# A change to a kernel

A Trainium2 kernel in raw Bass. Each change is traced through the code before it is run; then its result is given, and at the end why.

## The inputs

From the reference program:

~~~python
D_MODEL = 1024
BATCH = 1
SEQ = 512
DEPTH = 2
GRID_W = 64
CTX_LEN = 256
N_MIXERS = 2
N_CONV_LAYERS = (DEPTH + 1) // 2
N_ATTN_LAYERS = DEPTH // 2
CONV_WIDTH = 31
HEAD_DIM = 64
N_HEADS = D_MODEL // HEAD_DIM
N_KV_HEADS = N_HEADS // 4
GQA_GROUP = N_HEADS // N_KV_HEADS
QKV_DIM = (N_HEADS + 2 * N_KV_HEADS) * HEAD_DIM
WINDOW = 128
BLOCK = 128
ROPE_BASE = 10000.0
D_FF = 2816
FFN_CONV_WIDTH = 3
EPS = 1e-6
NEG = -1e30
DEPTH_2 = 1
MIX_WIDTH = D_MODEL
ATTN_HEADS = 6
ATTN_KV_HEADS = 2
ATTN_GROUP = ATTN_HEADS // ATTN_KV_HEADS
ATTN_WIDTH = ATTN_HEADS * HEAD_DIM
ATTN_KV_WIDTH = ATTN_KV_HEADS * HEAD_DIM
BLOCK_Q = 128
N_BUCKETS = 32
MAX_EXACT = N_BUCKETS // 2
MAX_DISTANCE = WINDOW
RWKV_HEADS = 6
RWKV_HEAD_DIM = 64
RWKV_WIDTH = RWKV_HEADS * RWKV_HEAD_DIM
D_DECAY_LORA = 32
D_AAA_LORA = 32
D_MV_LORA = 16
D_GATE_LORA = 64
RWKV_SHIFT_COLS = 3 * RWKV_WIDTH + D_DECAY_LORA + D_AAA_LORA + D_GATE_LORA
MEM_TOKENS = 256
MEM_HEADS = 4
CONV_WIDTH_2 = 3
def setup_inputs(seed=0):
    out = dict(first_inputs(seed))
    for name, value in second_inputs(seed + 1).items():
        if name != "x":
            out[name + "_2"] = value
    return out
def setup_inputs(seed=0):
    import zlib
    import numpy as np
    out = dict(_drawn_inputs(seed))
    spreads = {}
    factors = {'norm1_g': 3.09,
     'conv_b_pw1': 8.0,
     'conv_b_dw': 4.605,
     'conv_ln_g': 2.749,
     'conv_ln_b': 7.936,
     'conv_b_pw2': 4.519,
     'attn_sink': 64.0,
     'ffn_b_dw': 4.151,
     'attn_q_norm_2': 5.678,
     'attn_k_norm_2': 5.225,
     'attn_sinks_2': 41.488,
     'rwkv_w2_2': 8.394,
     'rwkv_k_k_2': 26.946,
     'rwkv_ln_b_2': 33.91,
     'mem_norm_g_2': 6.989,
     'mem_q_norm_2': 8.0,
     'mem_k_norm_2': 8.0,
     'conv_b_2': 11.91,
     'rel_bias_2': 4.381,
     'rwkv_a2_2': 3.026,
     'rwkv_k_a_2': 4.545,
     'rwkv_ln_w_2': 6.387,
     'ffn_norm_g_2': 2.743}
    for name, (base, spread) in spreads.items():
        noise = np.random.default_rng([zlib.crc32(name.encode()), seed]).standard_normal(out[name].shape)
        drawn = base * np.exp(spread * noise) if base else spread * noise
        out[name] = jnp.asarray(drawn.astype(out[name].dtype))
    for name, factor in factors.items():
        out[name] = (out[name] * factor).astype(out[name].dtype)
    return out
~~~

## The kernel

This version passes the check below. Parts that the changes do not touch are left out, as marked.

~~~python
from contextlib import ExitStack
import concourse.bass as bass
from concourse import mybir
import numpy as np
P = 128
D = 1024
KD = D // P
SEQ = 512
CTX = 256
TOK = SEQ + CTX
DFF = 2816
FT = DFF // P
HALF = FT // 2
HD = 64
TAPS = 31
PAD = TAPS // 2
# ... lines 17 to 22 stand in the diff
KAPPA = float(np.exp(-0.5))
NEG = -1e30
F32 = mybir.dt.float32
F32R = mybir.dt.float32r
U32 = mybir.dt.uint32
ALU = mybir.AluOpType
ACT = mybir.ActivationFunctionType
# ... lines 30 to 32 left out
def done(n):
    return n + LEAD
PARAM_ROWS = [
    ("c", 8), ("c_ctx", 8), ("ada_b", 96), ("norm1_g", 16), ("norm2_g", 16), ("final_g", 8),
    ("conv_b_pw1", 16), ("conv_w_dw", 8 * TAPS), ("conv_b_dw", 8), ("conv_ln_g", 8), ("conv_ln_b", 8),
# ... lines 38 to 43 left out
COL, _n = {}, 0
for _name, _rows in PARAM_ROWS:
    COL[_name] = _n
# ... lines 47 to 49 left out
STREAMS = [("pw1", 16, 8), ("pw2", 8, 8)]
# ... lines 51 to 58 left out
Q0, ROWS_OF, _q = {}, {}, 0
ROWS_AT = []
for _name, _chunks, _rows in STREAMS:
    Q0[_name], ROWS_OF[_name] = _q, _rows
# ... lines 63 to 66 left out
ADA_FIRST = 2 * D // 256
# ... lines 68 to 93 left out
    before = np.where(k >= q, 0.0, NEG).astype(np.float32)
    after = np.where(k <= q, 0.0, NEG).astype(np.float32)
# ... lines 96 to 120 left out
class Program:
    def __init__(self, nc, ctx, A):
# ... lines 123 to 129 left out
        def at(name, offset, shape, dt=F32):
            return nc.alloc_sbuf_tensor_at(name, [P] + shape, dt, offset=offset)
# ... lines 132 to 151 left out
        self.prm = at("prm", region(PT * P * 4), [PT * P])
# ... lines 153 to 172 left out
        self.mod_rows = at("mod_rows", self.mod_rows_at, [4 * 256])
# ... lines 174 to 183 left out
        self.mod_t = at("mod_t", r_s + 6 * ln, [2, P])
# ... lines 185 to 194 left out
        self.g2_lo = at("g2_lo", r_x + HALF * SEQ * 4, [HALF, SEQ], F32R)
        self.vw = SEQ + CTX + 4 * PAD
        r_tail = r_g + KD * (self.vw + TOK) * 4
        ada_tail = at("ada_tail", r_tail, [2, KD, 256])
        assert r_tail + 2 * KD * 256 * 4 <= r_g + 2 * HALF * TOK * 4
        ada_x = at("ada_x", r_x, [6, KD, 256])
# ... lines 201 to 206 stand in the diff
        self.pt = at("pt", r_pc + 2 * TOK * 4, [PT_RING, TOK])
        assert r_pc + (2 + PT_RING) * TOK * 4 <= r_g + KD * self.vw * 4
        self.cv = at("cv", r_g + KD * self.vw * 4, [KD, TOK])
        o = r_g
        def nxt(name, shape, dt=F32):
            nonlocal o
# ... lines 213 to 251 left out
        self.bias = nxt("bias", [6, 2 * P], F32R)
# ... lines 253 to 288 left out
        self.at = at
        self.ps = ctx.enter_context(nc.psum_tensor("ps", [P, 4096], F32))
    def sem(self, name, counting=True):
        return self.ctx.enter_context(self.nc.semaphore(name))
    def pair(self, n, lo=0, hi=TOK):
        return self.ps[:, n * 1024 + lo:n * 1024 + hi]
# ... lines 295 to 312 left out
def build_in(nc, ctx, A, out, stop):
    M = Program(nc, ctx, A)
    sem = M.sem
    ident, ones, head1 = M.kb[:, 0:P], M.kb[:, P:2 * P], M.kb[:, 2 * P:3 * P]
# ... lines 317 to 320 left out
    s_ada = [sem(f"s_ada{i}", False) for i in range(ADA_FIRST)]
# ... lines 322 to 327 left out
    hi_ready = sem("hi_ready")
    lo_ready = sem("lo_ready")
    tile_done = sem("tile_done")
    evac = sem("evac")
    ada_used = sem("ada_used")
# ... lines 333 to 335 left out
    sc_ready = sem("sc_ready")
    mod_rows = sem("mod_rows")
    mod_t = sem("mod_t")
    mod_ready = sem("mod_ready")
    sq_ready = sem("sq_ready")
    sq_used = sem("sq_used")
    stat_ready = sem("stat_ready")
    rms_ready = sem("rms_ready")
    rstd_ready = sem("rstd_ready")
    t_ready = sem("t_ready")
    y_ready = sem("y_ready")
    x_ready = sem("x_ready")
    h_ready = sem("h_ready")
    half_tile = sem("half_tile")
    half_h = sem("half_h")
    half_stat = sem("half_stat")
    half_sd = sem("half_sd")
    half_rt = sem("half_rt")
    half_back = sem("half_back")
    half_t = sem("half_t")
    half_y = sem("half_y")
    half_x = sem("half_x")
    rest_r = sem("rest_r")
    rest_t = sem("rest_t")
    rest_y = sem("rest_y")
    gate_ready = sem("gate_ready")
    v_ready = sem("v_ready")
    tap_done = sem("tap_done")
    pool_tap = sem("pool_tap")
    tap_prod = sem("tap_prod")
    cv_ready = sem("cv_ready")
# ... lines 367 to 372 stand in the diff
    mu_ready = sem("mu_ready")
    mid_ready = sem("mid_ready")
    taps_ready = sem("taps_ready")
    silu_ready = sem("silu_ready")
    prod_ready = sem("prod_ready")
    ghi_ready = sem("ghi_ready")
    g_ready = sem("g_ready")
    f_res = sem("f_res")
    rope_r = sem("rope_r")
    rope_c = sem("rope_c")
    turn_t = sem("turn_t")
    turn_c = sem("turn_c")
    att_s = sem("att_s")
# ... lines 386 to 388 left out
    att_t = sem("att_t")
    att_ea = sem("att_ea")
    att_ed = sem("att_ed")
    att_o = sem("att_o")
# ... lines 393 to 399 left out
    H_STAGE = ["start", "pw2", "down00", "down01", "wo", "down10", "down11", "w_out",
               "down20", "down21"]
    H = {s: 8 * (i + 1) for i, s in enumerate(H_STAGE)}
    order = ["start", "ada", "n10", "pw1", "ln", "pw2", "n20", "ffn0", "n11", "qkv", "attn", "wo",
# ... lines 404 to 406 left out
    streams_of = {"pw1": ["pw1"], "pw2": ["pw2"], "qkv": ["qkv"], "wo": ["wo"],
# ... lines 408 to 414 left out
    w_src = {"pw1": rows(A["conv_w_pw1"][0], 8), "pw2": rows(A["conv_w_pw2"][0], 8),
# ... lines 416 to 432 left out
    def load_stream(sp, name):
# ... lines 434 to 449 left out
        for i in range(4 * full, n):
            if name == "qkv" and i == 2:
                sp.wait_ge(tile_done, done(Q0["qkv"]))
# ... lines 453 to 456 left out
    def low_stream(pool, name, first=0, last=None):
        K, q0 = ROWS_OF[name], Q0[name]
        n, full = N_CHUNKS[name], N_CHUNKS[name] // 4
        def one(it, u):
            slot = (q0 + u) % 2
            pool.wait_ge(hi_ready, done(q0 + 4 * it + u + 1))
# ... lines 463 to 477 left out
    def low_rest(pool, name):
        K, q0 = ROWS_OF[name], Q0[name]
        for it, u in peeled_chunks(pool, N_CHUNKS[name]):
# ... lines 481 to 483 left out
            pool.wait_ge(hi_ready, done(q0 + 4 * it + u + 1))
            pool.tensor_tensor(M.w_lo[:, slot, 0:K * P], M.raw[:, slot, 0:K * P],
                               M.w_hi[:, slot, 0:K * P].bitcast(F32), ALU.subtract).then_inc(lo_ready, 1)
    def high(act, name, it, u):
# ... lines 488 to 497 left out
        act.wait_ge(tile_done, done(q0 + 4 * it + u + 1))
        act.activation(M.w_hi[:, slot, 0:K * P], M.raw[:, slot, 0:K * P], ACT.Copy).then_inc(hi_ready, 1)
    def high_first(act):
        for q in range(min(2, q_end)):
            act.wait_ge(s_raw[q], 16)
            act.activation(M.w_hi[:, q, 0:ROWS_AT[q] * P], M.raw[:, q, 0:ROWS_AT[q] * P], ACT.Copy)\
                .then_inc(hi_ready, 1)
# ... lines 505 to 510 left out
    def tile_products(pe, name, u, t0, tn, k, at=None, ends=None):
        K, q0 = ROWS_OF[name], Q0[name]
        slot, pair = (q0 + u) % 2, PW1_PAIR[u] if name == "pw1" else (q0 + u) % 4
# ... lines 514 to 516 left out
        at = t0 if at is None else at
# ... lines 518 to 522 left out
    def chunk_start(pe, name, it, u):
        q0 = Q0[name]
        pe.wait_ge(lo_ready, done(q0 + 4 * it + u + 1))
        if name == "pw1" and u % 2 == 0:
            pe.wait_ge(gate_ready, done(2 * it + u // 2))
        else:
            pe.wait_ge(evac, done(q0 + 4 * it + u - 3))
    def products(pe, name, it, u, segs, from_g=0):
        chunk_start(pe, name, it, u)
        for n, (t0, tn) in enumerate(segs):
# ... lines 533 to 536 left out
        mm.then_inc(tile_done, 1)
    LAG = 3
    def first_two(pe, name, segs, norm, between=None):
        for step in range(KD + LAG):
            for u, k in ((0, step), (1, step - LAG)):
# ... lines 542 to 551 left out
                if k == KD - 1:
                    mm.then_inc(tile_done, 1)
# ... lines 554 to 556 left out
    def first_two_halves(pe, name, norm, count):
        i, ni = NN[norm], SPLIT.index(norm)
        for part, (t0, t1) in enumerate(PARTS[norm][:count]):
            for step in range(KD + HALF_LAG):
# ... lines 561 to 564 left out
                for u, k in ((0, step), (1, step - HALF_LAG)):
# ... lines 566 to 574 left out
                    if k == KD - 1 and part == count - 1:
                        mm.then_inc(tile_done, 1)
    def last_two_halves(pe, name):
        norm = EARLY[name]
        at = {"pw2": (2, 7), "down01": (0, 5), "wo": (0, 5)}[name]
        for m, part in ((6, 0), (7, 0), (6, 1), (7, 1)):
# ... lines 581 to 589 left out
            mm.then_inc(tile_done if part else half_tile, 1)
# ... lines 591 to 602 left out
    def first_two_down(pe, name, segs, from_g):
        for u, ks in ((0, range(0, HALF - 1)), (1, range(0, 5)), (0, (HALF - 1,)), (1, range(5, HALF))):
# ... lines 605 to 611 left out
            if ks[-1] == HALF - 1:
                mm.then_inc(tile_done, 1)
# ... lines 614 to 659 left out
    REST = 40
# ... lines 661 to 663 left out
    def ada_load(sp, n):
        layer, column = (0, ADA_FIRST + n) if n < 12 else (1, n - 12) if n < 36 else (0, ADA_FIRST + 12 + n - 36)
        sp.wait_ge(ada_used, done(ADA_FIRST + n - 3))
        sp.dma_start(M.ada_ring[n % 4], ada_src[:, layer, :, column * 256:(column + 1) * 256])\
            .then_inc(s_ring[n % 4], 16)
    def pw1_sp(sp):
# ... lines 670 to 678 left out
        def pair(n):
            for t in (2 * n, 2 * n + 1):
                if t < REST:
                    ada_load(sp, t)
# ... lines 683 to 685 left out
        sp.wait_ge(ada_used, done(ADA_FIRST))
# ... lines 687 to 722 left out
    def start_act(act):
# ... lines 724 to 726 left out
        for n, bank in enumerate(PRM_BANKS):
# ... lines 728 to 733 left out
        act.activation(M.sc32[:, :, 0:2].rearrange("p k s -> p s k"),
                       M.prm[:, COL["c"]:COL["c"] + 16].rearrange("p (s k) -> p s k", s=2), ACT.Silu)\
            .then_inc(sc_ready, 1)
# ... lines 737 to 740 left out
    def ada_products(pe, weights, n):
        g = n // 4
        if n % 4 == 0 and g >= 2:
            pe.wait_ge(mod_rows, done(g - 1))
        at = mods_at(g) + n % 4 // 2 * P
# ... lines 746 to 750 left out
        mm.then_inc(ada_used, 2)
    def ada_pe(pe):
        pe.wait_ge(sc_ready, done(1))
        for n in range(0, ADA_FIRST, 2):
            if n == ADA_FIRST - 2:
# ... lines 756 to 759 left out
        pe.wait_ge(mod_rows, done(2))
        for n in range(4):
            mm = pe.transpose(M.pair(2, n * P, (n + 1) * P), M.mod_rows[:, n * P:(n + 1) * P], ident)
        mm.then_inc(mod_t, 1)
    MOD_REST = 96 - 16
    def turn_mods_pe(pe):
        pe.wait_ge(mod_rows, done(MOD_GROUPS))
        pe.wait_ge(s_modt, 32)
        for s in (0, 1):
            mm = pe.transpose(M.pair(3, s * MOD_REST, (s + 1) * MOD_REST), M.mod_t[0:MOD_REST, s, :],
                              ident[0:MOD_REST, 0:MOD_REST])
        mm.then_inc(mod_t, 1)
    def written(g):
        return g // 4 - (g % 4 < 2)
    def group_act(act, g, layer, column):
        act.wait_ge(ada_used, done(4 * g + 4))
        if g >= 4 and written(g):
            act.wait_ge(s_mod[g % 4], 64 * written(g))
        rows_ = M.mod_rows[:, g % 4 * 256:(g % 4 + 1) * 256]
        act.activation(rows_, M.ps[:, mods_at(g):mods_at(g) + 256], ACT.Copy).then_inc(mod_rows, 1)
        if g < 2:
            return
        act.wait_ge(mod_rows, done(g + 1))
        at = layer * 6 * D + column
# ... lines 784 to 787 left out
    def mods_back_act(act):
        for i in range(4):
            act.wait_ge(s_mod[i], 64 * written(MOD_GROUPS + i))
        act.wait_ge(v_ready, done(7))
        for s in (0, 1):
            act.dma_start(M.mod_t[0:MOD_REST, s, :],
                          mod_dram[s:s + 1, 16 * P:96 * P].rearrange("o (m p) -> (o m) p", p=P)).then_inc(s_modt, 16)
    def taps_pe(pe, j):
        pe.wait_ge(v_ready, done(j + 1))
        pe.wait_ge(diag_ready, done(j + 1))
        for tap in range(PE_TAPS):
            for t0, t1, at in ((0, SEQ, VLAT), (SEQ, TOK, VCTX)):
                mm = pe.matmul(M.pair(j % 2, t0, t1), M.diag[j % 2][tap],
# ... lines 801 to 806 stand in the diff
                pe.wait_ge(s_ring[t % 4], 16 * (t // 4 + 1))
            ada_products(pe, M.ada_ring[2 * n % 4:2 * n % 4 + 2], ADA_FIRST + 2 * n)
        def chunk(i):
            products(pe, "pw1", i // 4, i % 4, BOTH)
        first, second, third = pairs_of(0)
        first_two(pe, "pw1", BOTH, "n10")
# ... lines 813 to 817 left out
        for j in range(1, 8):
            first, *others = pairs_of(j)
            chunk(2 * j + 1)
            ada(first)
            if j < 7:
                chunk(2 * j + 2)
# ... lines 824 to 830 stand in the diff
    def norm_gains(dve, l, w):
        m0 = 48 * l + 8 * (1 + 3 * w)
        for s in (0, 1):
            c = COL[("norm1_g", "norm2_g")[w]] + 8 * l
            dve.scalar_tensor_tensor(out=M.scg[:, l, w, s, :], in0=M.mods[:, m0:m0 + 8, s], scalar=1.0,
                                     in1=M.prm[:, c:c + 8], op0=ALU.add, op1=ALU.mult)
    def ada_dve(dve):
        dve.wait_ge(mod_t, done(1))
# ... lines 839 to 842 left out
    def ada_rest_dve(dve):
        dve.wait_ge(mod_t, done(2))
        add_mods(dve, 16, 96, lambda s: M.pair(3, s * MOD_REST, (s + 1) * MOD_REST))
        dve.drain()
        dve.tensor_tensor(M.fmg[:, :], M.prm[:, COL["final_g"]:COL["final_g"] + KD],
                          M.prm[:, COL["mix_norm_g_2"]:COL["mix_norm_g_2"] + KD], ALU.mult)
        for l, w in ((0, 1), (1, 0), (1, 1)):
            norm_gains(dve, l, w)
        for s in (0, 1):
            c = COL["conv_b_pw2"]
            dve.tensor_tensor(M.b2g1[:, s, :], M.mods[:, 16:24, s], M.prm[:, c:c + 8], ALU.mult)
# ... lines 854 to 861 left out
    NORM_Q = {"n10": 0, "ln": Q0["pw2"], "n20": Q0["up00"], "n11": Q0["qkv"], "n21": Q0["up10"]}
    NORM_H = {"n20": "pw2", "n11": "down01", "n21": "wo"}
# ... lines 864 to 875 left out
    mem_t = sem("mem_t")
    def norm_pair(name):
        return 1 if name == "n10" else (NORM_Q[name] + 2) % 4
    def norm_pe(pe, name):
        i, pair, w = NN[name], norm_pair(name), NORM_W[name]
        pe.wait_ge(evac, done(NORM_Q[name]))
        pe.wait_ge(sq_used, done(7 * i + 7))
        for t0, tn in (BOTH if w == TOK else LAT):
            mm = pe.matmul(M.pair(pair, t0, t0 + tn), ones, M.n_t[:, 0, t0:t0 + tn], start=True, stop=True)
        mm.then_inc(stat_ready, 1)
# ... lines 886 to 894 left out
        t0, t1 = PARTS[norm][part]
# ... lines 896 to 906 left out
    def square_act(act, name, n):
        before = sums_before(name)
        t0, t1 = piece_cols(name, n)
# ... lines 910 to 924 left out
        act.activation(dst, src, ACT.Square).then_inc(sq_ready, 1)
    def add_square_dve(dve, name, n):
        if n == 0:
            return
        t0, t1 = piece_cols(name, n)
        dve.wait_ge(sq_ready, done(squares_before(name) + n + 1))
        if n > 1:
            dve.wait_ge(sq_used, done(sums_before(name) + n - 1))
        dve.tensor_tensor(M.n_t[:, 0, t0:t1], M.n_sq[:, n % 2, t0:t1], M.n_t[:, 0, t0:t1], ALU.add).then_inc(sq_used, 1)
    def half_sums(pe, norm, part):
        t0, t1 = PARTS[norm][part]
        nb, q = (t1 - t0) // P, NORM_Q[norm]
        pe.wait_ge(sq_used, done(sums_before(norm) + (7, 9)[part]))
        pe.wait_ge(evac, done(q - 3 + part))
# ... lines 939 to 942 left out
        mm.then_inc(half_stat, 1)
    def half_row(norm, part, which):
        t0, t1 = PARTS[norm][part]
        return M.gate[0:(t1 - t0) // P, which, SEQ + part * P:SEQ + (part + 1) * P]
    def half_root_act(act, norm, part):
        t0, t1 = PARTS[norm][part]
        nb, q = (t1 - t0) // P, NORM_Q[norm]
        act.wait_ge(half_stat, done(2 * SPLIT.index(norm) + part + 1))
        act.activation(half_row(norm, part, 1), M.pair((q + part) % 4, SEQ, SEQ + P)[0:nb, :], ACT.Sqrt, scale=1.0 / D,
                       bias=M.one[0:nb, 0:1]).then_inc(half_sd, 1)
    def half_root_dve(dve, norm, part):
        dve.wait_ge(half_sd, done(2 * SPLIT.index(norm) + part + 1))
        dve.reciprocal(half_row(norm, part, 0), half_row(norm, part, 1)).then_inc(half_rt, 1)
    def half_roots(pe, norm, part):
        t0, t1 = PARTS[norm][part]
        nb = (t1 - t0) // P
        at = part_cols(norm, part)[0]
# ... lines 960 to 962 left out
        else:
            pe.wait_ge(evac, done(NORM_Q[norm] - 1))
# ... lines 965 to 967 left out
        mm.then_inc(half_back, 1)
    def half_ps(norm, k):
        t0, t1 = PARTS[norm][0]
# ... lines 971 to 973 left out
    def half_times_dve(dve, norm, k):
        t0, t1 = PARTS[norm][0]
        ni = SPLIT.index(norm)
        a, b = part_cols(norm, 0)
        if k == 0:
            dve.wait_ge(half_back, done(2 * ni + 1))
# ... lines 980 to 984 left out
    def half_low_dve(dve, norm, k):
        t0, t1 = PARTS[norm][0]
        ni = SPLIT.index(norm)
        dve.wait_ge(half_y, done(8 * ni + k + 1))
        dve.scalar_tensor_tensor(out=M.x_lo[:, k, t0:t1], in0=half_ps(norm, k), scalar=half_scale(norm, 0, k)[1],
                                 in1=M.x_hi[:, k, t0:t1].bitcast(F32), op0=ALU.add, op1=ALU.subtract).then_inc(half_x, 1)
    def half_high_act(act, norm, k):
        t0, t1 = PARTS[norm][0]
        act.wait_ge(half_t, done(8 * SPLIT.index(norm) + k + 1))
        act.activation(M.x_hi[:, k, t0:t1], half_ps(norm, k), ACT.Identity, scale=1.0,
                       bias=half_scale(norm, 0, k)[1]).then_inc(half_y, 1)
    def rest_root(norm):
        t0, t1 = PARTS[norm][1]
        return M.n_t[:, 1, t0:t1]
    def rest_tile(norm, k):
        t0, t1 = PARTS[norm][1]
        return M.n_y[:, k % 2, 0:t1 - t0]
    def rest_root_act(act, norm):
        act.wait_ge(half_back, done(2 * SPLIT.index(norm) + 2))
        a, b = part_cols(norm, 1)
        act.activation(rest_root(norm), M.pair(norm_pair(norm), a, b), ACT.Copy).then_inc(rest_r, 1)
    def rest_high_act(act, norm, k):
        t0, t1 = PARTS[norm][1]
# ... lines 1008 to 1010 left out
        scale, shift = half_scale(norm, 1, k)
        act.activation(M.n_y[:, k % 2, t0:t1], rest_tile(norm, k), ACT.Identity, scale=scale, bias=shift)
        act.drain()
        act.activation(M.x_hi[:, k, t0:t1], M.n_y[:, k % 2, t0:t1], ACT.Copy).then_inc(rest_y, 1)
    def rest_pool(pool, norm):
        t0, t1 = PARTS[norm][1]
        ni = SPLIT.index(norm)
        def low(k):
            pool.wait_ge(rest_y, done(8 * ni + k + 1))
            pool.tensor_tensor(M.x_lo[:, k, t0:t1], M.n_y[:, k % 2, t0:t1], M.x_hi[:, k, t0:t1].bitcast(F32),
                               ALU.subtract).then_inc(x_ready, 1)
        pool.wait_ge(rest_r, done(ni + 1))
# ... lines 1023 to 1075 left out
    def early_act(act, stream, m):
        if stream in EARLY and m:
            square_act(act, EARLY[stream], m - 1)
        if stream == "down11":
            if m < KD:
                act.wait_ge(mem_t, done(m + 1))
# ... lines 1082 to 1105 left out
    mix_stat, mix_t, mix_sd = sem("mix_stat"), sem("mix_t"), sem("mix_sd")
    ffn2_stat, ffn2_sd = sem("ffn2_stat"), sem("ffn2_sd")
    scaled = sem("scaled")
    def parts_act(act, X, k):
        t0, t1 = X.cols
# ... lines 1111 to 1116 left out
        elif k == 0:
            act.wait_ge(tile_done, done(Q0["down11"]))
            act.wait_ge(g_ready, done(HALF * 4))
        act.activation(X.hi[:, k, :], M.h[:, k, t0:t1], ACT.Identity, scale=X.gain(k), bias=0.0).then_inc(X.high, 1)
# ... lines 1121 to 1127 left out
        t0, t1 = X.cols
# ... lines 1129 to 1145 left out
    def memo_stats_pe(pe):
        pe.wait_ge(MEMO.sum, done(7))
        pe.wait_ge(evac, done(Q0["mem_kv"] - 1))
        pe.matmul(memo_ps(), ones, M.n_t[:, 0, SEQ:TOK], start=True, stop=True).then_inc(mix_stat, 1)
    def mix_stats_pe(pe):
        pe.wait_ge(MIX.sum, done(7))
        pe.wait_ge(mix_sd, done(1))
        pe.wait_ge(evac, done(Q0["w_in"]))
        pe.matmul(odd(2), ones, M.n_t[:, 0, 0:SEQ], start=True, stop=True)
        pe.matmul(odd(3), ones, M.n_t[:, 1, 0:SEQ], start=True, stop=True).then_inc(mix_stat, 1)
    def memo_stats_act(act):
        act.wait_ge(mix_stat, done(1))
        act.activation(M.rm[:, :], memo_ps(), ACT.Sqrt, scale=1.0 / D, bias=eps_col).then_inc(mix_sd, 1)
    def mix_stats_act(act):
        act.wait_ge(mix_t, done(1))
        act.activation(M.rt0[:, :], M.rt0[:, :], ACT.Sqrt, scale=1.0 / D, bias=eps2_col).then_inc(mix_sd, 1)
        act.activation(M.r1[:, :], odd(2), ACT.Sqrt, scale=1.0 / D, bias=eps_col).then_inc(mix_sd, 1)
# ... lines 1163 to 1166 left out
    def mix_stats_dve(dve):
        dve.wait_ge(mix_stat, done(2))
        dve.tensor_scalar(M.rt0[:, :], odd(2), EPS, None, ALU.mult)
        dve.drain()
        dve.tensor_tensor(M.rt0[:, :], odd(3), M.rt0[:, :], ALU.add).then_inc(mix_t, 1)
# ... lines 1172 to 1174 left out
    def ffn2_stats_pe(pe):
        pe.wait_ge(FFN2.sum, done(7))
        pe.matmul(odd_bank("up20", 2), ones, M.n_t[:, 0, 0:SEQ], start=True, stop=True).then_inc(ffn2_stat, 1)
    def ffn2_stats_act(act):
        act.wait_ge(ffn2_stat, done(1))
        act.activation(M.rt[:, :], odd_bank("up20", 2), ACT.Sqrt, scale=1.0 / D, bias=eps_col).then_inc(ffn2_sd, 1)
# ... lines 1181 to 1184 left out
    def norm_act(act, name):
        i, pair, w = NN[name], norm_pair(name), NORM_W[name]
# ... lines 1187 to 1190 left out
        else:
# ... lines 1192 to 1194 left out
            act.wait_ge(stat_ready, done(i + 1))
            act.activation(M.n_y[:, 0, 0:w], M.pair(pair, 0, w), ACT.Sqrt, scale=1.0 / D, bias=eps_col)\
                .then_inc(rms_ready, 1)
# ... lines 1198 to 1202 left out
        for k in range(KD):
# ... lines 1204 to 1210 left out
            for s, t0, t1 in norm_segs(name):
                scale, shift = scale_of(name, k, s)
                ins = act.activation(dst[:, t0:t1], M.n_t[:, k % 2, t0:t1], fn, scale=scale, bias=shift)
            act.drain()
            act.activation(M.x_hi[:, k, 0:w], M.n_y[:, k % 2, 0:w], ACT.Copy).then_inc(y_ready, 1)
    def norm_dve(dve, name):
        i, pair, w = NN[name], norm_pair(name), NORM_W[name]
        if name == "ln":
            ln_root_dve(dve)
        else:
# ... lines 1221 to 1223 left out
            dve.wait_ge(rms_ready, done(i + (i < 2)))
# ... lines 1225 to 1228 left out
        def low(k):
            dve.wait_ge(y_ready, done(8 * i + k + 1))
# ... lines 1231 to 1238 left out
    def prime(eng, sems):
        for s_ in sems:
            eng.drain().then_inc(s_, LEAD)
# ... lines 1242 to 1251 left out
    out_t = sem("out_t")
    out_c = sem("out_c")
    h_count = {"start": "start", "ada": "start", "n10": "start", "pw1": "start", "ln": "start", "pw2": "pw2",
               "n20": "pw2", "ffn0": "down01", "n11": "down01", "qkv": "down01", "attn": "down01", "wo": "wo",
               "n21": "wo", "ffn1": "down11", "final": "down11", "mix": "down11", "w_in": "down11",
               "mixers": "down11", "w_out": "w_out", "ffn2_norm": "w_out", "ffn2": "down21"}
    def finish_pe(pe):
        pe.wait_ge(h_ready, done(H[h_count[order[-1]]]))
        pe.wait_ge(evac, done(q_end))
        pe.wait_ge(x_ready, done(8 * sum(st in NN for st in order)))
        for t in range(SEQ // P):
            for k in range(KD):
                mm = pe.transpose(M.pair(t, k * P, (k + 1) * P), M.h[:, k, t * P:(t + 1) * P], ident)
            mm.then_inc(out_t, 1)
    def finish_dve(dve):
        for t in range(SEQ // P):
            dve.wait_ge(out_t, done(t + 1))
# ... lines 1269 to 1274 left out
    M.rows_out_t = rows_out
# ... lines 1276 to 1279 left out
    VLAT, VCTX = PAD, SEQ + 3 * PAD
    DVE_TAPS = TAPS - PE_TAPS - POOL_TAPS
    NEXT_AT = 12
    def pw1_dve(dve):
        q0 = Q0["pw1"]
        cw = COL["conv_w_dw"]
        def gated(j):
            dve.wait_ge(tile_done, done(q0 + 2 * j + 2))
            dve.wait_ge(gate_ready, done(j + 1))
            for t0, t1, at in ((0, SEQ, VLAT), (SEQ, TOK, VCTX)):
                ins = dve.scalar_tensor_tensor(out=M.vp[:, j % 3, at:at + t1 - t0], in0=M.pair(j % 2, t0, t1),
                                               scalar=M.col("conv_b_pw1", j), in1=M.gate[:, j % 2, t0:t1],
                                               op0=ALU.add, op1=ALU.mult)
            ins.then_inc(v_ready, 1)
        dve.wait_ge(zero_ready, done(3))
        gated(0)
# ... lines 1296 to 1305 stand in the diff
                    o = M.pair(j % 2, t0, t1)
                    step = (2 * DVE_TAPS + 1) * j + 2 * i + n
                    if i:
# ... lines 1309 to 1317 stand in the diff
        if n == 0:
            act.wait_ge(v_ready, done(j + 1))
            if j >= 2:
                act.wait_ge(tap_done, done((2 * DVE_TAPS + 1) * (j - 1)))
        elif m >= PT_RING:
            act.wait_ge(pool_tap, done(m - PT_RING + 1))
        dst = M.pt[:, m % PT_RING, :] if n else M.pc[:, j % 2, :]
        tap = PE_TAPS + n
        c = COL["conv_w_dw"] + tap * 8 + j
        for t0, t1, at in ((0, SEQ, VLAT), (SEQ, TOK, VCTX)):
            ins = act.activation(dst[:, t0:t1], M.vp[:, j % 3, at - PAD + tap:at - PAD + tap + t1 - t0], ACT.Identity,
                                 scale=M.prm[:, c:c + 1], bias=0.0)
        ins.then_inc(tap_prod, 1)
    def sum_pool(pool, j, n):
        m = SUMS * j + n - 1
        acc = M.pc[:, j % 2, :]
        pool.wait_ge(tap_prod, done(POOL_TAPS * j + n + 1))
        if n > 1:
            pool.wait_ge(pool_tap, done(m))
        pool.tensor_tensor(acc, acc, M.pt[:, m % PT_RING, :], ALU.add).then_inc(pool_tap, 1)
    def pw1_act(act):
        groups = 0
        def sigmoid(j):
            act.wait_ge(tile_done, done(Q0["pw1"] + 2 * j + 1))
            if j >= 2:
                act.wait_ge(v_ready, done(j - 1))
            act.activation(M.gate[:, j % 2, :], M.pair(2), ACT.Sigmoid,
                           bias=M.col("conv_b_pw1", j + 8)).then_inc(gate_ready, 1)
# ... lines 1346 to 1349 left out
            while 2 * groups + 1 <= n:
                g = groups
                layer, column = ((0, 2048 + g * 1024) if g < 3 else (1, (g - 3) * 1024) if g < 9 else (0, 5 * D))
                group_act(act, g + 2, layer, column)
                groups += 1
        sigmoid(0)
# ... lines 1356 to 1361 stand in the diff
                sigmoid(j + 1)
            if j < 6:
                weights(2 * j + 4)
# ... lines 1365 to 1371 stand in the diff
        weights(16)
        weights(17)
        groups_to(pairs_of(7)[-1])
        mods_back_act(act)
# ... lines 1376 to 1389 stand in the diff
                               stop=(k == KD - 1))
        mm.then_inc(mu_ready, 1)
    def ln_rows():
        return M.pair((Q0["pw2"] + 1) % 4, 0, P)[0:6, :]
    def ln_row(which):
        return M.gate[0:6, 1, which * P:(which + 1) * P]
    def ln_pe(pe):
        i = NN["ln"]
        pe.wait_ge(evac, done(NORM_Q["ln"]))
        for k in range(KD):
            pe.wait_ge(sq_ready, done(8 * i + k + 1))
# ... lines 1401 to 1403 left out
            mm.then_inc(sq_used if k < KD - 1 else stat_ready, 1)
        pe.wait_ge(ln_rt, done(1))
        for b in range(6):
            mm = pe.matmul(M.pair(norm_pair("ln"), b * P, (b + 1) * P), ident[0:6, b:b + 1].to_broadcast([6, P]),
                           ln_row(0), start=True, stop=True)
        mm.then_inc(ln_back, 1)
    def ln_square_act(act, k):
# ... lines 1411 to 1416 left out
        act.activation(M.n_sq[:, k % 2, :], M.cv[:, k, :], ACT.Square).then_inc(sq_ready, 1)
    def ln_root_act(act):
        act.wait_ge(stat_ready, done(NN["ln"] + 1))
        act.activation(ln_row(1), ln_rows(), ACT.Sqrt, scale=1.0 / D, bias=M.one[0:6, 0:1]).then_inc(ln_sd, 1)
    def ln_root_dve(dve):
        dve.wait_ge(ln_sd, done(1))
        dve.reciprocal(ln_row(0), ln_row(1)).then_inc(ln_rt, 1)
        dve.wait_ge(ln_back, done(1))
    def diag_pool(pool, j):
        if j >= 2:
            pool.wait_ge(pe_taps, done(j - 1))
        for tap in range(PE_TAPS):
            c = COL["conv_w_dw"] + tap * 8 + j
            ins = pool.tensor_scalar(M.diag[j % 2][tap], ident, M.prm[:, c:c + 1], None, ALU.mult)
        ins.then_inc(diag_ready, 1)
    def pw1_pool(pool):
# ... lines 1433 to 1435 left out
        for j in range(8):
            for n in range(1, 5):
                sum_pool(pool, j, n)
            if j < 6:
                low_stream(pool, "pw1", 2 * j + 4, 2 * j + 5)
            for n in range(5, 8):
# ... lines 1442 to 1448 stand in the diff
        low_stream(pool, "pw2", 0, 8)
    def mean_dve(dve):
        pair = Q0["pw2"] % 4
        dve.wait_ge(mu_ready, done(1))
        for k in range(KD):
            dve.scalar_tensor_tensor(out=M.cv[:, k, :], in0=M.pair(pair), scalar=-1.0 / D, in1=M.cv[:, k, :],
                                     op0=ALU.mult, op1=ALU.add).then_inc(cv_cent, 1)
    def pw2_act(act):
        q0 = Q0["pw2"]
        def gains(m, parts):
            for s, (t0, tn) in parts:
                o = M.pair((q0 + m) % 4, t0, t0 + tn)
                ins = act.activation(o, o, ACT.Identity, scale=M.mods[:, 16 + m, s:s + 1],
                                     bias=M.b2g1[:, s, m:m + 1])
            ins.then_inc(f_res, 1)
        def piece(n):
            m, part = PIECES[n]
            if part:
                act.wait_ge(tile_done, done(q0 + m + 1))
            else:
                act.wait_ge(half_tile, done(m - 5))
            gains(m, [(part, BOTH[part])])
        for m in range(6):
            high(act, "pw2", m // 4, m % 4)
            act.wait_ge(tile_done, done(q0 + m + 1))
            gains(m, enumerate(BOTH))
            early_act(act, "pw2", m)
        root_table(act)
        tail_act(act, "pw2", piece)
    def pw2_dve(dve):
        q0 = Q0["pw2"]
        def piece(n):
# ... lines 1481 to 1483 left out
            ins = dve.tensor_tensor(M.h[:, m, t0:t1], M.pair((q0 + m) % 4, t0, t1), M.h[:, m, t0:t1], ALU.add)
            if part:
                ins.then_inc(evac, 1)
            dve.drain().then_inc(h_ready if part else half_h, 1)
        for m in range(6):
            dve.wait_ge(f_res, done(m + 1))
            dve.tensor_tensor(M.h[:, m, :], M.pair((q0 + m) % 4), M.h[:, m, :], ALU.add).then_inc(evac, 1)
            dve.drain().then_inc(h_ready, 1)
            early_dve(dve, "pw2", m)
        tail_dve(dve, "pw2", piece)
    def ffn_cols(b, tap, t, hf, j):
# ... lines 1495 to 1501 left out
    def up_act(act, b, hf, w):
# ... lines 1503 to 1505 left out
        for i in range(2 * HALF):
# ... lines 1507 to 1515 left out
            else:
                act.wait_ge(tile_done, done(q0 + 4 * it + u + 1))
            for t, pr, dst in ((0, pa, M.f_a), (1, pb, M.f_b)):
                ins = act.activation(dst[:, slot, 0:w], M.pair(pr, 0, w), ACT.Identity,
                                     scale=ffn_cols(b, zero_tap, t, hf, j), bias=ffn_cols(b, None, t, hf, j))
# ... lines 1521 to 1527 left out
    def up_dve(dve, b, hf, w):
# ... lines 1529 to 1532 left out
        for it, u in chunks(dve, 2 * HALF):
            if b == 2:
                o = M.pair((q0 + u) % 4, 0, w)
                dve.wait_ge(tile_done, done(q0 + 4 * it + u + 1))
# ... lines 1537 to 1563 left out
            dve.drain().then_inc(evac, 2)
# ... lines 1565 to 1574 left out
    def piece_dve(dve, name, n, gain):
        m, part = PIECES[n]
        norm, q0 = EARLY[name], Q0[name]
        t0, t1 = PARTS[norm][part]
        a, b = part_cols(norm, part)
        if part:
            dve.wait_ge(tile_done, done(q0 + m + 1))
        else:
            dve.wait_ge(half_tile, done(2 * SPLIT.index(norm) + m - 5))
        o = M.h[:, m, t0:t1]
        dve.scalar_tensor_tensor(out=o, in0=M.pair((q0 + m) % 4, a, b), scalar=gain, in1=o, op0=ALU.mult, op1=ALU.add)
        if part:
            dve.drain().then_inc(evac, 1)
        dve.drain().then_inc(h_ready if part else half_h, 1)
    def down_dve(dve, b, hf, w):
# ... lines 1590 to 1594 left out
        for m in range(8):
# ... lines 1596 to 1598 left out
            dve.wait_ge(tile_done, done(q0 + m + 1))
# ... lines 1600 to 1607 left out
            dve.drain().then_inc(evac, 1)
# ... lines 1609 to 1612 left out
        def __init__(self, scores, nk, parts, place, at=0, sink=None):
# ... lines 1614 to 1618 left out
    SCALE = HD ** -0.5
# ... lines 1620 to 1646 left out
    def att_pe(pe, X):
        n_u = len(X.units)
        def scores(u):
# ... lines 1650 to 1654 left out
            mm.then_inc(att_s, 1)
        def turn(u):
            x = X.units[u]
            pe.wait_ge(att_n, done(X.u0 + u + 1))
            for m, (k0, nk, _) in enumerate(x.parts):
# ... lines 1660 to 1669 left out
                mm.then_inc(att_t, 1)
        def values(g, quarter):
# ... lines 1672 to 1680 left out
            if quarter == 3:
                mm.then_inc(att_o, 1)
# ... lines 1683 to 1692 left out
    def bring_out(eng, copy, X, u, which, turned, brought):
        x, g = X.units[u], X.group_of[u]
        for m, (k0, nk, by) in enumerate(x.parts):
# ... lines 1696 to 1699 left out
            if g >= 2:
                eng.wait_ge(att_o, done(X.g0 + g - 1))
# ... lines 1702 to 1704 left out
    def att_dve(dve, X):
        n_u = len(X.units)
        def negated(u):
            x, b = X.units[u], u % 4
            dve.wait_ge(att_s, done(X.u0 + u + 1))
# ... lines 1710 to 1739 left out
    def att_act(act, X):
        n_u = len(X.units)
        def exps(u):
            x, b = X.units[u], u % 4
            act.wait_ge(att_m, done(X.u0 + u + 1))
            if u >= 3:
                act.wait_ge(att_t, done(X.t0 + X.turned[u - 3]))
            if x.sink:
                act.activation(M.sm_e[:, b:b + 1], M.sm_neg[:, b:b + 1], ACT.Exp, scale=1.0, bias=x.sink[0])
            act.activation(X.p[:, u % 3, 0:x.nk], M.pair(u % 2, x.at, x.at + x.nk), ACT.Exp, scale=SCALE,
                           bias=M.sm_neg[:, b:b + 1], accum_out=M.sm_sum[:, b:b + 1])
# ... lines 1751 to 1753 left out
        def high_part(g):
            grp = X.groups[g]
            act.wait_ge(att_o, done(X.g0 + g + 1))
# ... lines 1757 to 1769 left out
    def qkv_act(act):
# ... lines 1771 to 1775 left out
        for n in range(12):
            high(act, "qkv", n // 4, n % 4)
            act.wait_ge(tile_done, done(q0 + n + 1))
            pr = (q0 + n) % 4
            if n < 8:
                if n >= 4:
                    act.wait_ge(q_sum, done(n - 3))
                act.activation(M.qs[:, n % 4, :], M.pair(pr, 0, SEQ), ACT.Copy).then_inc(evac, 1)
# ... lines 1784 to 1881 left out
        before, after = M.fr[:, 2 * P:3 * P], M.fr[:, 3 * P:4 * P]
# ... lines 1883 to 1972 left out
    T_S = Steps("step_t", [f"head{i}" for i in (6, 7, 0, 1, 2, 3, 4, 5)] + ["mkd", "rr", "kd", "vt", "mv", "bias"]
                + ["ss"] + [f"z{n}" for n in N4] + [f"a{c}" for c in C3]
                + ["g0", "cum0", "cum1", "nrm0", "bonus0", "nrm1", "g1", "cum2", "bonus1", "nrm2", "g2", "bonus2"]
                + [x for n in N4 for x in tensor_steps(n)] + ["x0a3", "ua3", "x0b3", "ub3", "y3", "yt3"])
# ... lines 1977 to 2131 left out
    def w_in_act(act):
# ... lines 2133 to 2136 left out
        for p in range(17):
            high(act, "w_in", p // 4, p % 4)
            if p == 0:
                act.activation(M.fr2[:, :], M.kb[:, 0:2 * P], ACT.Copy)
                S_S.mark(act.activation(M.sk2[:, :, :], M.sinks[:, 16:22].unsqueeze(2).to_broadcast([P, 6, 2]), ACT.Copy,
                                        scale=1.0 / (HD * SCALE)), "fr")
            if p >= SHIFTED_AT:
                V_S.after(act, f"y{p}")
                c = W_IN_ORDER[p]
                S_S.mark(act.activation(M.pj[:, c, :], M.pair((Q0["w_in"] + p) % 4, 0, SEQ), ACT.Identity,
                                        scale=M.omu[:, c - 5:c - 4], bias=0.0), f"os{p}")
# ... lines 2148 to 2178 left out
            if p == 15:
                T_S.after(act, "bias")
                for n in range(3):
                    ins = act.activation(M.bias[:, 2 * n:2 * n + 2, :], halves(odd(BIAS_BANK[n])), ACT.Copy,
                                         scale=1.0 / SCALE)
# ... lines 2184 to 2395 left out
    def rw_pre_pe(pe):
# ... lines 2397 to 2427 left out
        def roots(c):
# ... lines 2429 to 2432 left out
            for n in N4:
                for a in (0, 1):
                    at = 8 * c + 2 * n + a
                    mm = pe.matmul(M.ps[head_rows(a), n * P:(n + 1) * P], M.kn[:, 1, at:at + 1].to_broadcast([P, HD]),
                                   ident, start=True, stop=True)
# ... lines 2438 to 2458 left out
        at = (6 + hh % 2) * 512 + (hh // 2) * HD
        return M.ps[:, at:at + HD]
    def bank(b, n=384, at=0):
# ... lines 2462 to 2643 left out
    def w_out_part(pe, u_, ks):
# ... lines 2645 to 2648 left out
        if ks == LATE:
            mm.then_inc(tile_done, 1)
# ... lines 2651 to 2656 left out
    def rw_act(act):
# ... lines 2658 to 2670 left out
        def turned(n):
            T_S.after(act, f"yt{n}")
            for c in C3:
                ins = act.activation(M.y1[:, c, :], bank(6, P, c * P), ACT.Identity,
                                     scale=M.col("rwkv_ln_w_2", c), bias=M.col("rwkv_ln_b_2", c))
# ... lines 2676 to 2706 left out
        for step in (deviation, turned, high_part):
# ... lines 2708 to 2795 left out
        for step in (variance, normed, gated, low_part):
            step(3)
    def w_out_dve(dve):
# ... lines 2799 to 2803 left out
        for m in range(8):
# ... lines 2805 to 2807 left out
            dve.wait_ge(tile_done, done(q0 + m + 1))
            o = M.h[:, m, 0:SEQ]
            dve.tensor_tensor(o, M.pair((q0 + m) % 4, 0, SEQ), o, ALU.add).then_inc(evac, 1)
# ... lines 2811 to 2813 left out
    M.n_param_dma = count_param_dmas()
    block = ctx.enter_context(nc.Block())
    @block.sync
    def _(sp):
        prime(sp, [])
        start_sp(sp)
        ada_first_load(sp, range(ADA_BY_ACT, ADA_FIRST))
# ... lines 2821 to 2827 left out
    def _(pool):
        prime(pool, [rest_t, P_S.sem, lo_ready, zero_ready, diag_ready, pool_tap, tap_prod])
# ... lines 2830 to 2844 left out
        pool.memset(M.vp[:, :, :], 0.0).then_inc(zero_ready, 1)
        for name in used_streams:
# ... lines 2847 to 2857 left out
                rw_pool(pool)
                low_stream(pool, name, 2, 8)
                continue
            if name == "pw1":
                pw1_pool(pool)
            elif name != "pw2":
# ... lines 2864 to 2870 stand in the diff
        ada_first_load(act, range(ADA_BY_ACT))
        act.wait_ge(zero_ready, done(1))
        start_act(act)
        for st in order:
            if st == "final":
                tables_act(act)
# ... lines 2877 to 2893 left out
            if st == "pw2":
# ... lines 2895 to 2900 left out
            if st == "wo":
                plain_high(act, "wo")
            if st in ("ffn0", "ffn1", "ffn2"):
                b, w = int(st[3]), TOK if st == "ffn0" else SEQ
                for hf in (0, 1):
                    up_act(act, b, hf, w)
# ... lines 2907 to 2913 stand in the diff
                mean_pe(pe)
                ln_pe(pe)
            if st == "n10":
                ada_pe(pe)
            elif st in NN and st != "ln" and st not in SPLIT:
                norm_pe(pe, st)
            if st == "w_in":
                w_in_pe(pe)
            if st == "mixers":
                pe.wait_ge(evac, done(Q0["w_out"]))
# ... lines 2924 to 2932 left out
            if st == "pw2":
                stream_pe(pe, "pw2", lambda it, u: BOTH, norm="ln")
# ... lines 2935 to 2953 left out
    def _(dve):
        prime(dve, [ln_rt, half_h, half_rt, half_t, half_x, sq_used, evac, mod_ready, rstd_ready, t_ready, x_ready, h_ready, v_ready, tap_done, cv_cent,
# ... lines 2956 to 3014 left out
~~~

## The check

Each version is built for the chip and then run in the instruction-level simulator with its race detector on. The run must end, and the outputs must be finite and agree with the reference within bounds. A version can fail by a data race, a semaphore race, a deadlock, NaN or inf, wrong values, a read of memory that it has not written, or a refusal by the build. The simulator fills memory that was never written with NaN and refuses most reads of bytes that still belong to an earlier tile.

## Change 1, to the kernel above

~~~diff
--- before.py
+++ after.py
@@ -17,6 +17,8 @@
 PE_TAPS = 1
 POOL_TAPS = 10
 PT_RING = 3
+LATE_DVE = 7
+LATE_POOL = 1
 EPS = 1e-6
 GN_EPS = 64e-5
 L2_EPS = 1e-12
@@ -201,6 +203,7 @@
         ada_s = at("ada_s", r_s, [2, KD, 256])
         self.ada_first = [ada_x[:, i, :, :] for i in range(6)] + [ada_tail[:, i, :, :] for i in range(2)]
         self.ada_ring = [ada_tail[:, i, :, :] for i in range(2)] + [ada_s[:, i, :, :] for i in range(2)]
+        self.late = at("late", r_tail, [LATE_POOL + LATE_DVE, P])
         self.vp = at("vp", r_g, [3, self.vw])
         r_pc = r_g + (3 * self.vw * 4 + 31) // 32 * 32
         self.pc = at("pc", r_pc, [2, TOK])
@@ -367,6 +370,8 @@
     cv_cent = sem("cv_cent")
     diag_ready = sem("diag_ready")
     pe_taps = sem("pe_taps")
+    late_diag = sem("late_diag")
+    pe_late = sem("pe_late")
     ln_sd = sem("ln_sd")
     ln_rt = sem("ln_rt")
     ln_back = sem("ln_back")
@@ -801,6 +806,22 @@
                                M.vp[:, j % 3, at - PAD + tap:at - PAD + tap + t1 - t0], start=(tap == 0),
                                stop=(tap == PE_TAPS - 1))
         mm.then_inc(pe_taps, 1)
+    def late_diag_act(act):
+        act.wait_ge(ada_used, done(ADA_FIRST + REST - 2))
+        for n in range(LATE_POOL + LATE_DVE):
+            c = COL["conv_w_dw"] + (PE_TAPS + POOL_TAPS - LATE_POOL + n) * 8 + 7
+            ins = act.activation(M.late[:, n, :], ident, ACT.Identity, scale=M.prm[:, c:c + 1], bias=0.0)
+        ins.then_inc(late_diag, 1)
+    def late_taps_pe(pe):
+        pe.wait_ge(v_ready, done(8))
+        pe.wait_ge(late_diag, done(1))
+        for n in range(LATE_POOL + LATE_DVE):
+            tap = PE_TAPS + POOL_TAPS - LATE_POOL + n
+            for t0, t1, at in ((0, SEQ, VLAT), (SEQ, TOK, VCTX)):
+                mm = pe.matmul(M.pair(2, t0, t1), M.late[:, n, :],
+                               M.vp[:, 7 % 3, at - PAD + tap:at - PAD + tap + t1 - t0], start=(n == 0),
+                               stop=(n == LATE_POOL + LATE_DVE - 1))
+        mm.then_inc(pe_late, 1)
     def pw1_pe(pe):
         def ada(n):
             for t in (2 * n, 2 * n + 1):
@@ -824,7 +845,7 @@
             taps_pe(pe, j)
             for n in others:
                 ada(n)
-        turn_mods_pe(pe)
+        late_taps_pe(pe)
     def add_mods(dve, lo, hi, turned):
         for s in (0, 1):
             dve.tensor_tensor(M.mods[:, lo:hi, s], turned(s), M.prm[:, COL["ada_b"] + lo:COL["ada_b"] + hi], ALU.add)
@@ -1296,10 +1317,11 @@
         for j in range(8):
             dve.wait_ge(v_ready, done(j + 1))
             dve.wait_ge(pe_taps, done(j + 1))
-            for i in range(DVE_TAPS):
+            late = LATE_DVE if j == 7 else 0
+            for i in range(DVE_TAPS - late):
                 if i == NEXT_AT and j < 7:
                     gated(j + 1)
-                tap = PE_TAPS + POOL_TAPS + i
+                tap = PE_TAPS + POOL_TAPS + late + i
                 for n, (t0, t1, at) in enumerate(((0, SEQ, VLAT), (SEQ, TOK, VCTX))):
                     src = M.vp[:, j % 3, at - PAD + tap:at - PAD + tap + t1 - t0]
                     w = M.prm[:, cw + tap * 8 + j:cw + tap * 8 + j + 1]
@@ -1309,9 +1331,18 @@
                         dve.wait_ge(tap_done, done(step - 1))
                     dve.scalar_tensor_tensor(out=o, in0=src, scalar=w, in1=o, op0=ALU.mult, op1=ALU.add)\
                         .then_inc(tap_done, 1)
-            dve.wait_ge(tap_done, done((2 * DVE_TAPS + 1) * (j + 1) - 1))
-            dve.wait_ge(pool_tap, done(SUMS * (j + 1)))
-            dve.tensor_tensor(M.pair(j % 2), M.pc[:, j % 2, :], M.pair(j % 2), ALU.add).then_inc(tap_done, 1)
+            step = (2 * DVE_TAPS + 1) * j + 2 * (DVE_TAPS - late)
+            if j == 7:
+                dve.wait_ge(tap_done, done(step))
+                dve.wait_ge(pool_tap, done(SUMS * 8 - LATE_POOL))
+                dve.tensor_tensor(M.pc[:, 1, :], M.pc[:, 1, :], M.pair(1), ALU.add).then_inc(tap_done, 1)
+                dve.wait_ge(tap_done, done(step + 1))
+                dve.wait_ge(pe_late, done(1))
+                dve.tensor_tensor(M.pair(1), M.pc[:, 1, :], M.pair(2), ALU.add).then_inc(tap_done, 1)
+            else:
+                dve.wait_ge(tap_done, done(step))
+                dve.wait_ge(pool_tap, done(SUMS * (j + 1)))
+                dve.tensor_tensor(M.pair(j % 2), M.pc[:, j % 2, :], M.pair(j % 2), ALU.add).then_inc(tap_done, 1)
     SUMS = POOL_TAPS - 1
     def tap_act(act, j, n):
         m = SUMS * j + n - 1
@@ -1356,6 +1387,8 @@
         weights(2)
         weights(3)
         for j in range(8):
+            if j == 7:
+                late_diag_act(act)
             for n in range(5):
                 tap_act(act, j, n)
             if j < 7:
@@ -1365,7 +1398,7 @@
             if j:
                 copy_conv(act, j - 1)
             groups_to(pairs_of(j)[1])
-            for n in range(5, POOL_TAPS):
+            for n in range(5, POOL_TAPS - LATE_POOL if j == 7 else POOL_TAPS):
                 if j < 6 and n == POOL_TAPS - 1:
                     weights(2 * j + 5)
                 tap_act(act, j, n)
@@ -1376,14 +1409,16 @@
         copy_conv(act, 7)
     def copy_conv(act, j):
         pair = j % 2
-        act.wait_ge(tap_done, done((2 * DVE_TAPS + 1) * (j + 1)))
+        act.wait_ge(tap_done, done((2 * DVE_TAPS + 1) * (j + 1) - (2 * LATE_DVE - 1 if j == 7 else 0)))
         act.activation(M.cv[:, j, :], M.pair(pair), ACT.Identity, bias=M.col("conv_b_dw", j)).then_inc(cv_ready, 1)
         act.wait_ge(cv_ready, done(j + 1))
         act.drain().then_inc(evac, 2)
     def mean_pe(pe):
         pair = Q0["pw2"] % 4
-        pe.wait_ge(evac, done(Q0["pw2"] - 4))
+        pe.wait_ge(evac, done(Q0["pw2"] - 2))
         for k in range(KD):
+            if k == 5:
+                turn_mods_pe(pe)
             pe.wait_ge(cv_ready, done(k + 1))
             for t0, tn in BOTH:
                 mm = pe.matmul(M.pair(pair, t0, t0 + tn), ones, M.cv[:, k, t0:t0 + tn], start=(k == 0),
@@ -1442,7 +1477,7 @@
                 sum_pool(pool, j, n)
             if j < 7:
                 diag_pool(pool, j + 1)
-            for n in range(8, POOL_TAPS):
+            for n in range(8, POOL_TAPS - LATE_POOL if j == 7 else POOL_TAPS):
                 sum_pool(pool, j, n)
             if j < 6:
                 low_stream(pool, "pw1", 2 * j + 5, 2 * j + 6)
@@ -2864,7 +2899,7 @@
                 low_stream(pool, name)
     @block.scalar
     def _(act):
-        prime(act, [mod_rows, hi_ready, start_c, sc_ready, sq_ready, rms_ready, ln_sd, half_sd, half_y, rest_r, rest_y, y_ready, gate_ready, cv_ready,
+        prime(act, [mod_rows, late_diag, hi_ready, start_c, sc_ready, sq_ready, rms_ready, ln_sd, half_sd, half_y, rest_r, rest_y, y_ready, gate_ready, cv_ready,
                     mid_ready, silu_ready, ghi_ready, f_res, mem_ready, MIX.high, MIX.sq, MEMO.high, MEMO.sq, FFN2.high, FFN2.sq, mix_sd,
                     ffn2_sd, turn_c, fr_ready, q_hi, att_p, att_ea, att_h, S_S.sem])
         rows_load(act)
@@ -2907,7 +2942,7 @@
                     plain_high(act, f"down{b}{hf}")
     @block.tensor
     def _(pe):
-        prime(pe, [ln_back, half_tile, half_stat, half_back, pe_taps, mod_t, tile_done, ada_used, start_t, stat_ready, mu_ready, mem_t, out_t, mix_stat, ffn2_stat, rope_r, turn_t, att_s, att_t, att_o, T_S.sem])
+        prime(pe, [ln_back, half_tile, half_stat, half_back, pe_taps, pe_late, mod_t, tile_done, ada_used, start_t, stat_ready, mu_ready, mem_t, out_t, mix_stat, ffn2_stat, rope_r, turn_t, att_s, att_t, att_o, T_S.sem])
         start_pe(pe)
         for st in order:
             if st == "ln":
~~~

### Trace

1. The hunks, in diff order.
- Constants: LATE_DVE=7, LATE_POOL=1.
- `M.late`: [8, 128] fp32 at r_tail, 4096 bytes per partition, overlapping `ada_tail`.
- Semaphores `late_diag` and `pe_late` are added.
- `late_diag_act` writes `late` on ScalarE. `late_taps_pe` multiplies it with `vp` slot 1 into pair 2 (banks 4, 5).
- `pw1_pe` ends with `late_taps_pe` instead of `turn_mods_pe`.
- `pw1_dve`: channel tile 7 has fewer taps and a new two-step sum through `pc[:, 1]`.
- `pw1_act`: `late_diag_act` at j=7, one pool tap fewer there, and a new count in `copy_conv(7)`.
- `mean_pe`: the evac wait rises from 12 to 14, and `turn_mods_pe` runs at k=5.
- `pw1_pool`: one sum fewer at j=7. The prime lists gain both semaphores.

2. Is each tap of j=7 counted exactly once? DVE_TAPS = 31-1-10 = 20.
- PE `taps_pe`: tap 0.
- `tap_act`: n=0..4, then `range(5, 9)`, so n=0..8, taps 1..9.
- Late: 1+10-1+n for n=0..7, taps 10..17.
- DVE: 11+7+i for i=0..12, taps 18..30.
All 31 appear once. The late scale column is `COL + tap*8 + 7`, the same form as `tap * 8 + j`. For j<7, `late` is 0 and the old ranges return.

3. DVE counts. Each earlier j adds 41 to `tap_done` (40 taps and one sum), so 287 stand before j=7. Its first two operations, i=0, follow `pe_taps` done(8). At i=1, n=0, step=289 and the wait is done(288), which is the completion of i=0, n=0. The last, i=12, n=1, has step=312 and waits 311, then raises the count to 313. The new `step` is 287+26=313, so `dve.wait_ge(tap_done, done(step))` covers every tap. The two sums give 314 and 315. `copy_conv(7)` waits 328-(14-1)=315. For j=0 step=40, equal to the old 41-1, and `copy_conv(0)` waits 41.

4. Does the pool side agree? SUMS=9. In j=7, n runs 1..4, 5..7, then `range(8, 9)`. The last has m=63+8-1=70, waits tap_prod 79 and raises `pool_tap` to 71. ScalarE produces 70+9=79. DVE waits 72-1=71. The ring wait for n=8 is done(70-3+1=68), met by earlier sums. DVE therefore modifies `pc[:, 1]` only after the last pool write.

5. Are the two sums legal and ordered? The first takes `pc` (SBUF) and pair 1 (PSUM) and writes SBUF. The second takes `pc` and pair 2 and writes pair 1. Each has one PSUM input, within the Trainium skill's PSUM page, which allows VectorE at most one. The read-after-write on `pc`, and the overwrite of pair 1 after its read, are both held by `dve.wait_ge(tap_done, done(step + 1))`. Pair 2 is read after `pe_late`. Output width is 768 fp32, as in the other sums.

6. Who held pair 2 before the late products? `sigmoid(7)` reads it and raises `gate_ready` to 8. `gated(7)` waits for that before raising `v_ready` to 8, and `late_taps_pe` waits `v_ready` done(8). The last gate chunk is 14, earlier on PE. Both late segments lie within one bank each (0..512, 512..768); n=0 starts each group and n=7 stops it. Meanwhile DVE uses banks 2 and 3. The next writer of pair 2 is the `ln_back` matmul of `ln_pe` (pair (16+2)%4=2), behind evac done(16), hence behind `copy_conv(7)` and the DVE read.

7. Does `late` overwrite live data? One ada slot is 8*256*4 = 8192 bytes, so the 4096 bytes lie in `ada_tail[0]`, which is ring slot 0. With REST=40 the last load there is t=36, consumed by pair n=18 with slots 0 and 1. That pair takes `ada_used` to 8+38=46. `late_diag_act` waits done(8+40-2=46). Loads 38 and 39 go to slots 2 and 3 in `ada_s`. The load of t=36 has landed because PE waited on `s_ring` before the products. `cv` ends exactly at r_tail, and `pt` ends below `cv`, so neither overlaps.

8. Can ScalarE's wait for 46 close a cycle? It stands at j=7, ahead of its taps. Pair 18 needs load 36, which waits `ada_used` done(8+36-3=41), met by pair 16. Its index is n=44, g=11, so PE waits `mod_rows` done(10), group 9. Group 9 is `groups`=7, issued once the argument reaches 15. The body of `pairs_of` is left out. Every call is indexed at [1] and 20 pairs exist with three at j=0; any near-even split puts at least 15 at j=6. Chunk 15 waits evac done(12), from `copy_conv(5)` in ScalarE's j=6. Even if pair 18 follows `taps_pe(7)`, that needs `v_ready` 8, raised inside DVE's j=6, and diag 8, made in Pool's j=6. None needs ScalarE's j=7. The exact SP order of lines 687 to 722 is unseen.

9. ScalarE writes `late` from `ident` with a [P,1] scale, and the increment rides on the eighth activation. That queue is strict FIFO by the Trainium skill's tensor-engine page, and the increment is attached to an engine instruction. PE waits for `late_diag` done(1). Both semaphores are primed by their own incrementing engine, so LEAD is present. `vp` slot 7%3=1 is not refilled, since `gated` stops at 7.

10. Removing `turn_mods_pe` from the end of `pw1_pe` removes a hidden order: its `s_modt` wait followed `copy_conv(6)`. `mean_pe` writes pair 0, last read by `copy_conv(6)`. The new wait done(16-2=14) is seven copies of 2, exactly through j=6. That restores the protection the old evac 12 alone would not give.

11. Turning at k=5: PE has waited for cv_ready 5, then needs `mod_rows` done(MOD_GROUPS) and s_modt 32. On ScalarE `mods_back_act` precedes `copy_conv(7)` and needs only `s_mod` and `v_ready` 7. The final DVE sum needs `pe_late`, which precedes `mean_pe` on PE. No loop forms. The transposes write pair 3 and the open mean groups sit in banks 0 and 1, so no accumulation bits are cleared. `ada_rest_dve` waits mod_t 2; its call site is left out, but it is absent from the fully visible j loop. Placed after it, the wait is met by k=5, ahead of `mu_ready`.

12. `mod_t` now lives longer. It sits at r_s+6*ln. The `v_ready` 7 wait suggests it shares gate slot 0, but those allocations are left out. The printed ln rows use `gate[0:6, 1, ...]`, and the `ln_square_act` writes follow centering, hence `mu_ready`, hence the turn in PE order. No visible writer comes between.

13. Weighing: counts, banks and tap coverage agree. The riskiest new access is `late` over ring slot 0, closed by `act.wait_ge(ada_used, done(ADA_FIRST + REST - 2))`. Remaining doubt lies in unseen SP ordering, the `ada_rest_dve` call site and the semaphore total. The forecast is a pass.

Verdict before the run: it passes the check (chance of passing: 86 in 100).

### Result

The version passed the check.

## Why change 1 passed

A near version failed with a data race:

~~~text
PsumBankConflict: PSUM bank conflict (core 0): PE WRITE(ps) and the earlier DVE WRITE(ps) both use PSUM bank 0, partitions 0-31, and nothing orders them: the earlier instruction is DVE instruction #329 and engine PE is only synchronized with DVE instructions through #314.
[cut]
~~~

From that version to this one:

~~~diff
--- before.py
+++ after.py
@@ -1416,5 +1416,5 @@
     def mean_pe(pe):
         pair = Q0["pw2"] % 4
-        pe.wait_ge(evac, done(Q0["pw2"] - 4))
+        pe.wait_ge(evac, done(Q0["pw2"] - 2))
         for k in range(KD):
             if k == 5:
~~~

`mean_pe` opens by writing pair 0 (`Q0["pw2"] % 4` is 16 % 4), where VectorE also accumulates channel tile 6. Before the change, `pw1_pe` ended in `turn_mods_pe`. Its `s_modt` wait depended on DMAs that ScalarE issues after `copy_conv(6)`, so PE was ordered behind tile 6's sum.

The change puts `late_taps_pe` there and moves the turn to k=5. PE then waits only for `v_ready` 8, raised by `gated(7)` at i=12 of j=6, plus `late_diag` and older counts. Tap operations i=12..19 and the sum on pair 0 still follow on VectorE.

`pe.wait_ge(evac, done(Q0["pw2"] - 2))` closes this. It asks for 14, which is seven copies of 2, and `copy_conv(6)` waits for 41*7 = 287 `tap_done` first.

The near version asked for 12, which is six copies. Its message names a PE write and an earlier DVE write in bank 0, with PE synchronized only through #314 while the write is #329. Likely #314 is the last write of `gated(7)` and #329 a tile 6 tap; the message names neither. The deciding rule, that different engines' accesses to one bank and quadrant must be ordered, comes from the message and the Trainium skill's PSUM page.

On a chip. No chip run of this version is shown, and a pass in the simulator leaves that open.

The trace in hindsight. Step 10 decided it: it found the order lost with `turn_mods_pe` and counted evac 14 through j=6. The near run confirms that 12 is too few.

Step 8 is false in "Every call is indexed at [1]": the last printed call is `groups_to(pairs_of(7)[-1])`. Its conclusion about group 9 at j=6 also rested on a guess, "any near-even split", since the body of `pairs_of` is left out. Step 6 is too narrow in "Meanwhile DVE uses banks 2 and 3": the late products wait for `v_ready` 8, so VectorE may still be on tile 6 in banks 0 and 1; banks 4 and 5 stay free of it either way. Steps 8, 11 and 12 leaned on unseen SP order, the `ada_rest_dve` call site and the gate layout.

The pass settles those doubts for the simulator, and the semaphore total for the build. Step 13 ranked `late` over the ring slot as riskiest; the near run shows that the pair 0 write was a real risk too.

To carry over. When a block with waits is moved later on an engine's queue, list what those waits ordered indirectly, and recount the next PSUM writer's own wait against the last access by another engine to that bank.
